# A change to a kernel

A Trainium2 kernel in Tile for eight cores. Each change is traced through the code before it is run; then its result is given, and at the end why.

## The inputs

From the reference program:

~~~python
D_MODEL = 1024
BATCH = 1
SEQ = 1024
DEPTH = 1
EPS = 1e-6
SSM_WIDTH = 512
SSM_GROUP = 16
SSM_GROUPS = SSM_WIDTH // SSM_GROUP
SSM_STATE = 64
DT_MIN = 1e-3
DT_MAX = 1e-1
NSA_HEADS = 8
NSA_KV_HEADS = 2
GQA_RATIO = NSA_HEADS // NSA_KV_HEADS
HEAD_DIM = 64
NSA_WIDTH = NSA_HEADS * HEAD_DIM
KV_WIDTH = NSA_KV_HEADS * HEAD_DIM
CMP_LEN = 32
CMP_STRIDE = 16
CMP_HIDDEN = 256
SLC_LEN = 64
N_SEL = 16
N_LOCAL = 2
WINDOW = 512
Q_BLOCK = 128
BIG = 1e4
REL_BUCKETS = 32
REL_MAX_DIST = 128
D_FF = -(-8 * D_MODEL // (3 * 256)) * 256
IN_SIZES = [SSM_WIDTH, NSA_WIDTH] + [KV_WIDTH] * 6 + [3 * NSA_HEADS, 2 * D_MODEL]
IN_COLS = sum(IN_SIZES)
IN_SPLITS = [int(v) for v in np.cumsum(IN_SIZES)[:-1]]
kernel_name = "hybrid_s5_nsa_gated_block"
~~~

The reference program's inputs, by name, type and shape, before any split over the cores:

~~~text
x: bfloat16 [1, 1024, 1024]
norm_mix_g: bfloat16 [1, 1024]
w_in: bfloat16 [1, 1024, 3864]
ssm_a_re: bfloat16 [1, 32, 64]
ssm_a_im: bfloat16 [1, 32, 64]
ssm_log_dt: bfloat16 [1, 32]
ssm_b_re: bfloat16 [1, 32, 64, 16]
ssm_b_im: bfloat16 [1, 32, 64, 16]
ssm_c_re: bfloat16 [1, 32, 16, 64]
ssm_c_im: bfloat16 [1, 32, 16, 64]
ssm_d: bfloat16 [1, 512]
ssm_w_glu: bfloat16 [1, 512, 512]
w_up_ssm: bfloat16 [1, 512, 1024]
cmp_pos_k: bfloat16 [1, 32, 64]
cmp_pos_v: bfloat16 [1, 32, 64]
cmp_w1_k: bfloat16 [1, 2048, 256]
cmp_w2_k: bfloat16 [1, 256, 64]
cmp_w1_v: bfloat16 [1, 2048, 256]
cmp_w2_v: bfloat16 [1, 256, 64]
rel_bias: bfloat16 [32, 8]
w_up_nsa: bfloat16 [1, 512, 1024]
w_out: bfloat16 [1, 1024, 1024]
norm_ffn_g: bfloat16 [1, 1024]
w_ffn_gate: bfloat16 [1, 1024, 2816]
w_ffn_up: bfloat16 [1, 1024, 2816]
w_ffn_down: bfloat16 [1, 2816, 1024]
norm_final_g: bfloat16 [1024]
~~~

## The kernel

This version passes the check below. Parts that the changes do not touch are left out, as marked.

~~~python
import math
import numpy as np
import ml_dtypes
import concourse.bass as bass
from concourse import mybir, replica_groups
from concourse.replica_groups import PhysicalAddress
BF = mybir.dt.bfloat16
F32 = mybir.dt.float32
AF = mybir.ActivationFunctionType
OP = mybir.AluOpType
AX = mybir.AxisListType
NEG = -1e30
TWO_PI = 2.0 * math.pi
MAGIC = 12582912.0
EPS = 1e-6
GROUPS = [list(range(8))]
SBUF_BYTES = 207 * 1024
S5_BYTES = 52 * 1024
def input_shard_spec():
    a = ("core_a", "core_b", "hbm")
    return {
        "x": (None, a, None),
# ... lines 23 to 37 left out
def _bucket(d):
    n = np.maximum(d, 0)
    nf = np.maximum(n, 1).astype(np.float32)
    large = 16 + (np.log(nf / np.float32(16)) / np.float32(math.log(128 / 16)) * np.float32(16)).astype(np.int32)
    large = np.minimum(large, 31)
    return np.where(n < 16, n, large)
def _onehot(d):
    oh = np.zeros((33, d.size), np.float32)
    b = _bucket(d)
    ok = d >= 0
    oh[b[ok], np.nonzero(ok)[0]] += 1.0
    oh[31, ok] -= 1.0
    oh[32, ~ok] = 1.0
    return oh
def _bf(a):
    return np.ascontiguousarray(a).astype(ml_dtypes.bfloat16)
def kernel(tc, ins, outs):
    nc = tc.nc
    V, S, P, T, D = nc.vector, nc.scalar, nc.gpsimd, nc.tensor, nc.sync
# ... lines 57 to 83 left out
    with (
        tc.sbuf_pool(name="all", bufs=1) as kp,
        tc.tile_pool(name="dram", bufs=1, space=bass.MemoryType.DRAM) as dp,
        tc.psum_pool(name="psb", bufs=2) as pb,
        tc.psum_pool(name="pss", bufs=4) as pss,
    ):
        def big(nm, dt=F32):
            return pb.tile([128, 1024 if dt == F32 else 2048], dt, name=nm, tag="big")
        def sm(nm, dt=F32):
            return pss.tile([128, 512 if dt == F32 else 1024], dt, name=nm, tag="sm")
        plan = {"phase": 0.0, "s5": 0.0}
        arenas = {"main": (0, SBUF_BYTES - S5_BYTES, []), "s5": (SBUF_BYTES - S5_BYTES, SBUF_BYTES, [])}
        def room(shape, dt, arena="main"):
            lo_, hi_, tiles = arenas[arena]
            n = int(np.prod(shape[1:])) * (4 if dt == F32 else 2)
            n = (n + 31) // 32 * 32
            at = lo_
            for lo, hi in sorted((o, o + s_) for o, s_, e_ in tiles if e_ >= plan["s5" if arena == "s5" else "phase"]) + [(hi_, hi_)]:
                if lo - at >= n:
                    return at, n
                at = max(at, hi)
            return None, n
        def sb(shape, dt, nm, end=9, arena="main"):
            off, n = room(shape, dt, arena)
            assert off is not None, (nm, n, plan["phase"])
            arenas[arena][2].append((off, n, end))
            return kp.tile(shape, dt, name=nm, offset=off, tag="at_" + nm, bufs=1)
        def phase(p):
            plan["phase"] = p
# ... lines 113 to 120 left out
        with tc.collective(replica_groups=GROUPS, shared_outs=[t_[:] for t_ in (kk, vv, qq, uq, hg, z, oall)], sems=7) as cc:
            sems = list(cc.sems)
            def exchange(dst, src, **pattern):
                sem = sems.pop(0)
                inc = cc.remote_dma_broadcast_einops(dst, src, remote_sem=sem, **pattern)
                cc.wait_inc(sem, inc, acquire=[dst])
            def a2a(dst, src, pattern):
                exchange(dst, src, rearrange=pattern)
# ... lines 129 to 131 left out
            def bulk(out, in_, depth=2, after=None):
                d_ = D.dma_start(out=out, in_=in_)
                if after is not None:
                    tc.add_manual_dep(d_.ins, after.ins.name, mybir.DependencyInfo(mybir.DependencyClass.Sync, mybir.DependencyReason.DATA), reason="bulk start")
                if len(chain) >= depth:
                    tc.add_manual_dep(d_.ins, chain[-depth].ins.name, mybir.DependencyInfo(mybir.DependencyClass.Sync, mybir.DependencyReason.DATA), reason="bulk chain")
                chain.append(d_)
# ... lines 139 to 150 left out
            CC = sb([64, 256], BF, "CC", 3.9)
# ... lines 152 to 155 left out
            def load_kv(k):
                D.dma_start(out=wkv[:, k:k + 2], in_=wr[:, k:k + 2, 1024:1816])
# ... lines 158 to 199 left out
            def spin(n):
                pz = big("spin")
                for _ in range(n):
                    T.matmul(pz[:, 0:512], zero[:, 0:128], zero[:], start=True, stop=True)
# ... lines 204 to 226 left out
            def rstd_of(src, nm, junk):
                ss = sb([128, 1], F32, "ss_" + nm)
                S.activation(junk, src, AF.Square, accum_out=ss[:])
                ms = sb([128, 1], F32, "ms_" + nm)
                V.tensor_scalar(ms[:], ss[:], 1.0 / 1024, EPS, OP.mult, OP.add)
                r = sb([128, 1], F32, "r_" + nm)
                P.tensor_tensor(r[:], ms[:], mhalf[:], OP.pow)
                return r
            wgr = ins["w_ffn_gate"][0].rearrange("(p k) n -> p k n", k=8)
            wur = ins["w_ffn_up"][0].rearrange("(p k) n -> p k n", k=8)
            wdr = ins["w_ffn_down"][0].rearrange("(m p) n -> p m n", p=128)
            wgu, wdt = [], []
            def load_gu(c, after=None, e0=0, ne=2):
                w_ = 384 if c < 3 else 256
                if e0 == 0:
                    wgu.append(sb([128, 2, 8, w_], BF, "wgu%d" % c, 9, arena="s5"))
                for e in range(e0, ne):
                    bulk(wgu[c][:, e], (wgr, wur)[e][:, :, 384 * c:384 * c + w_], after=after)
                    after = None
            def load_d(c):
                n = 4 if c < 2 else 3
                t_ = sb([128, n, 1024], BF, "wd%d" % c, 9, arena="s5" if c == 0 else "main")
                wdt.append(t_)
                for e in range(0, n, 2):
                    f = min(e + 2, n)
                    bulk(t_[:, e:f], wdr[:, 4 * c + e:4 * c + f])
            def sf(shape, nm, dt=F32):
                return sb(shape, dt, nm, 4, arena="s5")
            s5v = {}
            def s5_setup():
                are, aim = lam[:, 0:4], lam[:, 4:8]
                sh3 = [128, 4, 16]
                def rnd(dst, src, E=V):
                    k_ = sf(list(dst.shape), "rk%d" % rnd.n)
                    rnd.n += 1
                    E.tensor_scalar(k_[:], src, MAGIC, None, OP.add)
                    E.tensor_scalar(k_[:], k_[:], MAGIC, None, OP.subtract)
                    E.tensor_tensor(dst, src, k_[:], OP.subtract)
# ... lines 265 to 279 left out
                tj = sf([128, 4, 128], "tj")
                P.tensor_tensor(tj[:], f8r[:].unsqueeze(2).to_broadcast([128, 4, 128]), jrow.unsqueeze(1).to_broadcast([128, 4, 128]), OP.mult)
                angj = sf([128, 2, 512], "angj")
                tjf = tj[:].rearrange("p g n -> p (g n)")
                mg = sf(sh3, "mg")
                V.tensor_tensor(mg[:], xx[:].unsqueeze(2).to_broadcast(sh3), ncst.unsqueeze(1).to_broadcast(sh3), OP.mult)
                S.activation(mg[:], mg[:], AF.Exp)
                tn = sf(sh3, "tn")
                V.tensor_tensor(tn[:], ft[:].unsqueeze(2).to_broadcast(sh3), ncst.unsqueeze(1).to_broadcast(sh3), OP.mult)
                ang = sf([128, 2, 64], "ang")
                rnd(ang[:, 0], tn[:].rearrange("p g n -> p (g n)"))
# ... lines 291 to 304 left out
                V.tensor_tensor(den[:], den[:], t4[:], OP.add)
                V.reciprocal(den[:], den[:])
                V.tensor_scalar(Bx[0:64].rearrange("p g c -> p (g c)"), Bx[0:64].rearrange("p g c -> p (g c)"), -1.0, None, OP.mult)
                yield
                R_ = sf(sh3, "R_", BF)
                I_ = sf(sh3, "I_", BF)
# ... lines 311 to 313 left out
                cpl = {E: [sf([128, 1024 if E is P else 512], "cpl%d%d" % (n, b), BF) for b in range(2)] for n, E in enumerate((V, P))}
                def cplx(nm, i0, n, a_, b_2, op, E):
                    o = sf([128, 4, n, 16], nm, BF)
                    sh = [128, 4, n, 16]
                    u1, u2 = (c_[:, 0:64 * n].rearrange("p (g n c) -> p g n c", g=4, n=n) for c_ in cpl[E])
                    E.tensor_tensor(u1, R_[:, :, i0:i0 + n].unsqueeze(3).to_broadcast(sh), a_[:].unsqueeze(2).to_broadcast(sh), OP.mult)
                    E.tensor_tensor(u2, I_[:, :, i0:i0 + n].unsqueeze(3).to_broadcast(sh), b_2[:].unsqueeze(2).to_broadcast(sh), OP.mult)
                    E.tensor_tensor(o[:], u1, u2, op)
                    return o
                CB = cplx("CB", 8, 8, Cb, Ca, OP.subtract, P)
                yield
# ... lines 325 to 355 left out
                V.tensor_tensor(qi[:], qi[:], den[:], OP.mult)
                qrb = qr[:].unsqueeze(2).to_broadcast(sh3)
                qib = qi[:].unsqueeze(2).to_broadcast(sh3)
                yield
                bs = sf(sh3, "bs", BF)
# ... lines 361 to 371 left out
                CA = cplx("CA", 0, 16, Ca, Cb, OP.add, P)
                yield
                PB = cplx("PB", 7, 8, bs, bx, OP.add, V)
                yield
                psp = sm("ps_pt", BF)
                PT = sf([128, 8, 128], "PT", BF)
# ... lines 378 to 387 left out
                rho = sf([128, 4, 128], "rho")
                P.tensor_copy(rho[:], mg[:, :, 15:16].to_broadcast([128, 4, 128]))
                P.memset(rho[:, :, 0:1], 0.0)
                s5v.update(rho=rho)
# ... lines 392 to 398 left out
                MT = sf([128, 4, 128], "MT", BF)
                V.tensor_tensor(MT[:], psm[:].rearrange("p (g m) -> p g m", g=4), mask.unsqueeze(1).to_broadcast([128, 4, 128]), OP.mult)
                s5v.update(MT=MT, rho=rho)
                yield
            def s5_run():
# ... lines 404 to 410 left out
                U = sf([128, 4, 128], "U", BF)
# ... lines 412 to 426 left out
                G = sf([128, 512], "G")
# ... lines 428 to 457 left out
            def step(n, gen=setup):
                for _ in range(n):
                    next(gen, None)
            xn = sb([128, 1024], BF, "xn")
            xv = x[:].rearrange("t (p k) -> t k p", k=8)
            gmb = gmix[:].unsqueeze(2).to_broadcast([128, 8, 128])
            psx = sm("ps_xT", BF)
            psv = psx[:].rearrange("p (k t) -> p k t", k=8)
# ... lines 466 to 471 left out
            for hh in range(2):
                sl = slice(4 * hh, 4 * hh + 4)
                V.tensor_tensor(prod[:, sl], psv[:, sl], gmb[:, sl], OP.mult)
                S.copy(hhi[:, sl], prod[:, sl])
            S.activation(xn[:], x[:], AF.Square, accum_out=ss1[:])
            for hh in range(2):
                sl = slice(4 * hh, 4 * hh + 4)
                V.tensor_tensor(hlo[:, sl], prod[:, sl], hhi[:, sl], OP.subtract)
            ms1 = sb([128, 1], F32, "ms1")
            V.tensor_scalar(ms1[:], ss1[:], 1.0 / 1024, EPS, OP.mult, OP.add)
# ... lines 482 to 519 left out
            def q_mm(ks):
                for k in ks:
                    for hl in range(2):
                        T.matmul(pq[:], (hhi, hlo)[hl][:, k], wq[:, k], start=(hl == 0 and k == 0), stop=(hl == 1 and k == 7))
            q_mm(range(4))
            ksend = sb([128, 8, 3, 128], BF, "ksend", 0)
            for g in range(2):
                psk = big("ps_kt%d" % g, BF) if g == 0 else sm("ps_kt%d" % g, BF)
                for t in range(3):
                    T.transpose(psk[:, 128 * t:128 * t + 128], kx[t][:, g], ident)
                ksv = ksend[:, 4 * g:4 * g + 4].rearrange("p r t f -> p r (t f)")
                e_ = V.tensor_copy if g == 0 else S.copy
                e_(ksv, psk[:, 0:384].unsqueeze(1).to_broadcast([128, 4, 384]))
            T.matmul(psr[0:1, 0:368], tab[:], oht[:, 0:368], start=True, stop=True)
            T.matmul(psr[0:1, 512:896], tab[:], oht[:, 368:752], start=True, stop=True)
            rows = sb([1, 752], BF, "rows", 0)
            V.tensor_copy(rows[:, 0:368], psr[0:1, 0:368])
            V.tensor_copy(rows[:, 368:752], psr[0:1, 512:896])
            a2a(kk[:], ksend[:], "R p S t f -> S p R t f")
            step(1)
            q_mm(range(4, 8))
            drow = dp.tile([1, 752], BF, name="drow")
            D.dma_start(out=drow[:], in_=rows[:])
            hk = sb([128, 256], BF, "hk", 4)
            dra = drow[:]
            D.dma_start(out=hk[:], in_=bass.AP(dra.tensor, dra.offset + 368, [[1, 128], [1, 256]]))
            D.dma_start(out=fz[0:16, :], in_=bass.AP(dra.tensor, dra.offset, [[16, 16], [1, 128]]))
            vsend = sb([128, 8, 131], BF, "vsend", 0)
            for t, pp, o_ in ((0, pkv1, 384), (1, pkv2, 128)):
                src = pp[:, o_:o_ + 128].rearrange("p (g c) -> p g c", g=2).unsqueeze(2).to_broadcast([128, 2, 4, 64])
                dst = vsend[:, :, 64 * t:64 * t + 64].rearrange("p (g r) c -> p g r c", g=2)
                if t == 0:
                    V.tensor_scalar(dst, src, r1[:], None, OP.mult)
                else:
                    S.activation(dst, src, AF.Copy, scale=r1[:])
            V.tensor_scalar(vsend[:, :, 128:131], pkv2[:, 256:280].rearrange("p (s c) -> p s c", s=8), r1[:], None, OP.mult)
            V.tensor_scalar(r8[:], r1[:], 0.125, None, OP.mult)
            qx = sb([128, 8, 2, 64], BF, "qx", 0)
            pqv = pq[:].rearrange("p (h c) -> p h c", h=8)
            qsend = sb([128, 8, 128], BF, "qsend", 0)
            pu = sm("ps_u")
            def u_mm(ks):
                for k in ks:
                    T.matmul(pu[:], hhi[:, k], wu_[:, k], start=(k == 0), stop=(k == 7))
            V.tensor_scalar(qx[:, :, 0], pqv, r8[:], None, OP.mult)
            u_mm(range(4))
            for b in range(2):
                hs_ = slice(4 * b, 4 * b + 4)
                V.scalar_tensor_tensor(qx[:, hs_, 1], pqv[:, hs_], r8[:], qx[:, hs_, 0], OP.mult, OP.subtract)
                psq = sm("ps_qt%d" % b, BF)
                for h in range(4):
                    T.transpose(psq[:, 128 * h:128 * h + 128], qx[:, 4 * b + h].rearrange("p a c -> p (a c)"), ident)
                q_last = (S.copy if b == 0 else V.tensor_copy)(qsend[:, hs_].rearrange("p s t -> p (s t)"), psq[:, 0:512])
            a2a(qq[:], qsend[:], "R p S f -> S p R f")
            a2a(vv[:], vsend[:], "R p S f -> S p R f")
            w1_ = D.dma_start(out=w1bd[0:64, :, 0:64], in_=ins["cmp_w1_k"][0].rearrange("(l d) h -> d l h", d=64))
            tc.add_manual_dep(w1_.ins, q_last.ins.name, mybir.DependencyInfo(mybir.DependencyClass.Sync, mybir.DependencyReason.DATA), reason="behind q")
            D.dma_start(out=w1bd[64:128, :, 64:128], in_=ins["cmp_w1_v"][0].rearrange("(l d) h -> d l h", d=64))
            D.dma_start(out=wselt[:], in_=d_w[0:64, :].rearrange("p (g c) -> p g c", g=4))
            w2r = sb([128, 4, 64], BF, "w2r", 4)
            for t, nm in enumerate(["cmp_w2_k", "cmp_w2_v"]):
                D.dma_start(out=w2r[64 * t:64 * t + 64], in_=ins[nm][0].rearrange("(r h) d -> h r d", h=64))
            gsel = sb([128, 2], F32, "gsel", 4)
            d_gs = nc.inline_tensor(np.concatenate([np.tile(np.array([[1.0, 0.0]], np.float32), (4 * 128, 1)),
                                                    np.tile(np.array([[0.0, 1.0]], np.float32), (4 * 128, 1))]), name="c_gsel")
            pid = D.partition_id()
            D.dma_start(out=gsel[:], in_=d_gs[bass.ds(pid * 128, 128), :])
            for b in range(8):
                D.dma_start(out=dvec[16 * b:16 * b + 16, :], in_=ins["ssm_d"][0].rearrange("(g c) -> c g", g=4))
            u_mm(range(4, 8))
            ux = sb([128, 512], BF, "ux", 0)
            S.activation(ux[:], pu[:], AF.Copy, scale=r1[:])
            step(2)
            psut = sm("ps_ut", BF)
            for h in range(8):
                T.transpose(psut[0:64, 128 * h:128 * h + 128], ux[:, 64 * h:64 * h + 64], ident)
            qsw = sb([128, 8, 128], BF, "qsw", 4)
            V.tensor_copy(qsw[0:64], qq[64:128])
            V.tensor_copy(qsw[64:128], qq[0:64])
            step(1)
            S.activation(warm[:], mhalf[:], AF.Exp)
            wbr = []
            for t in range(4):
                t_ = sb([128, 8, 512], BF, "wbr%d" % t, 4)
                for h in range(2):
                    bulk(t_[:, 4 * h:4 * h + 4], wr[:, 4 * h:4 * h + 4, 1816 + 512 * t:1816 + 512 * t + 512], after=q_last if t == 0 else None)
                wbr.append(t_)
            psp_ = sm("ps_pos", BF)
            T.transpose(psp_[:, 0:32], post[:], ident[0:32, 0:32])
            posT = sb([128, 32], BF, "posT", 2)
            V.tensor_copy(posT[:], psp_[:, 0:32])
            phase(1)
            r05 = sb([128, 1], F32, "r05")
            V.tensor_scalar(r05[:], r1[:], 0.5, None, OP.mult)
            gT = sb([128, 4, 512], BF, "gT", 5)
            gat = sb([128, 8, 3], F32, "gat", 4)
            P.tensor_scalar(hid[:], ident, 0.5, None, OP.mult)
            osend = sb([128, 8, 64], BF, "osend", 4)
            sums = sb([128, 8, 3], F32, "sums", 4)
            mx = sb([128, 8, 3], F32, "mx", 4)
            obuf = sb([128, 8, 192], F32, "obuf", 4)
            eP = [sb([128, 1024], BF, "eP%d" % b, 4) for b in range(3)]
            pTs = [sb([128, 1024], BF, "pTs%d" % b, 4) for b in range(3)]
            eC = sb([128, 8, 64], BF, "eC", 4)
            pCT = sb([128, 4, 128], BF, "pCT", 4)
            st = {}
            phase(2.5)
            wglu = sb([128, 4, 512], BF, "wglu", 5)
            bulk(wglu[:], ins["ssm_w_glu"][0].rearrange("(k p) n -> p k n", p=128))
            wus = sb([128, 4, 1024], BF, "wus", 5)
            wun = sb([128, 4, 1024], BF, "wun", 5)
            wout = sb([128, 8, 1024], BF, "wout", 5)
            for t_, nm, n in ((wus, "w_up_ssm", 4), (wun, "w_up_nsa", 4), (wout, "w_out", 8)):
                v_ = ins[nm][0].rearrange("(k p) n -> p k n", p=128)
                for k in range(0, n, 2):
                    bulk(t_[:, k:k + 2], v_[:, k:k + 2])
            def scores(ps, i, t, j0):
                first, second, third = [], [], []
                for b0 in range(j0, i + 1, 4):
                    b1 = min(b0 + 4, i + 1)
                    o = ps[:, 128 * (b0 - j0):128 * (b1 - j0)]
                    bias = []
                    for j in range(b0, b1):
                        oj = ps[:, 128 * (j - j0):128 * (j - j0) + 128]
                        if j == i - 1 and j + 1 < b1:
                            bias.append((ps[:, 128 * (j - j0):128 * (j - j0) + 256], jmat, hk[:, 0:256]))
                        elif j == i - 1:
                            bias.append((oj, jmat, hk[:, 0:128]))
                        elif j == i and j == b0:
                            bias.append((oj, jmat, hk[:, 128:256]))
                        if t == 1 and i - j == 4:
                            bias.append((oj, jmat, h4))
                    first.append((o, qq[:, i], kk[:, b0:b1, t], True, False))
                    second.append((o, qsw[:, i], kk[:, b0:b1, t], False, not bias))
                    third += [b_ + (False, n == len(bias) - 1) for n, b_ in enumerate(bias)]
                for o_, a, b, st_, sp_ in first + second + third:
                    T.matmul(o_, a, b, start=st_, stop=sp_, skip_group_check=True)
            def stage1(u, i, t):
                j0 = 0 if t == 0 else max(0, i - 4)
                n = i + 1 - j0
                ps = big("pS")
                scores(ps, i, t, j0)
                V.tensor_reduce(mx[:, i, t:t + 1], ps[:, 0:128 * n], axis=AX.X, op=OP.max, negate=True)
                st[u] = (ps, j0, n)
            def exps(u, i, t):
                ps, j0, n = st[u]
                S.activation(eP[u % 3][:, 0:128 * n], ps[:, 0:128 * n], AF.Exp, bias=mx[:, i, t:t + 1], accum_out=sums[:, i, t:t + 1])
            def flip(u, i, t):
                ps, j0, n = st[u]
                pt = sm("pT", BF)
                for e in range(n):
                    T.transpose(pt[:, 128 * e:128 * e + 128], eP[u % 3][:, 128 * e:128 * e + 128], ident)
                (S.copy if t == 0 or u < 9 else V.tensor_copy)(pTs[u % 3][:, 0:128 * n], pt[:, 0:128 * n])
            def pv(u, i, t):
                ps, j0, n = st.pop(u)
                if t == 0:
                    st[i, "o"] = sm("pO")
                pO = st[i, "o"]
                for e in range(n):
                    T.matmul(pO[:, 64 * t:64 * t + 64], pTs[u % 3][:, 128 * e:128 * e + 128], vv[:, j0 + e, 64 * t:64 * t + 64], start=(e == 0), stop=(e == n - 1))
                if t == 1 and i > 1:
                    S.copy(obuf[:, i, 0:128], pO[:, 0:128])
            def combine(i0, i1, E=V):
                n = i1 - i0
                sl = sums[:, i0:i1]
                if E != "F":
                    V.tensor_scalar(sl, sl, 1e-30, None, OP.max)
                    V.reciprocal(sl, sl)
                    V.tensor_tensor(sl, sl, gat[:, i0:i1], OP.mult)
                if E == "S":
                    V.tensor_tensor(obuf[:, i0:i1, 128:192], obuf[:, i0:i1, 128:192], sl[:, :, 2:3].to_broadcast([128, n, 64]), OP.mult)
                    return
                if E == "F":
                    for i in range(i0, i1):
                        src = st[i, "o"] if i < 2 else obuf[:, i]
                        a_ = obuf[:, i, 128:192]
                        V.scalar_tensor_tensor(a_, src[:, 0:64], sums[:, i, 0:1], a_, OP.mult, OP.add)
                        st["sent"] = V.scalar_tensor_tensor(osend[:, i], src[:, 64:128], sums[:, i, 1:2], a_, OP.mult, OP.add)
                    return
                ob = obuf[:, i0:i1].rearrange("p i (t c) -> p i t c", t=3)
                E.tensor_tensor(ob, ob, sl.unsqueeze(3).to_broadcast([128, n, 3, 64]), OP.mult)
                E.tensor_tensor(ob[:, :, 0], ob[:, :, 0], ob[:, :, 1], OP.add)
                st["sent"] = E.tensor_tensor(osend[:, i0:i1], ob[:, :, 0], ob[:, :, 2], OP.add)
            def compress():
                psh = sm("ps_hb")
                for _ in range(4):
                    T.matmul(psh[:], zero[:, 0:128], zero[:], start=True, stop=True, skip_group_check=True)
                for l in range(32):
                    T.matmul(psh[:, 0:1], w1bd[:, l], posT[:, l:l + 1], start=(l == 0), stop=(l == 31))
                yield
                hb = sb([128, 1], F32, "hb", 4)
                V.tensor_copy(hb[:], psh[:, 0:1])
                psc = sm("ps_c")
                for l in range(32):
                    T.matmul(psc[:, 64 * (l // 16):64 * (l // 16) + 64], w1bd[:, l], kk[:, :, 2, l % 16:128:16], start=(l % 16 == 0), stop=(l % 16 == 15))
                yield
                hx1 = sb([128, 64], F32, "hx1", 4)
                S.activation(hx1[:], psc[:, 0:64], AF.Identity, bias=hb[:])
                V.tensor_tensor(hx[:, 0:63], psc[:, 65:128], hx1[:, 0:63], OP.add)
                hy = sb([128, 64], F32, "hy", 4)
                V.tensor_tensor(hy[:], hx[:], hx[:], OP.mult)
                V.tensor_scalar(hy[:], hy[:], 0.044715, 1.0, OP.mult, OP.add)
                V.tensor_tensor(hy[:], hy[:], hx[:], OP.mult)
                yield
                S.activation(hy[:], hy[:], AF.Tanh, scale=math.sqrt(2.0 / math.pi))
                V.tensor_scalar(hx[:], hx[:], 0.5, None, OP.mult)
                hs = sb([128, 64], BF, "hs", 4)
                V.scalar_tensor_tensor(hs[:], hy[:], 1.0, hx[:], OP.add, OP.mult)
                exchange(hg[:], hs[:], repeat="R p f -> S p R f")
                yield
            def w2_masks():
                for g in range(2):
                    V.tensor_scalar(w2m[0:64, 4 * g:4 * g + 4, 0:64], w2r[0:64], gsel[0:64, g:g + 1], None, OP.mult)
                    V.tensor_scalar(w2m[0:64, 4 * g:4 * g + 4, 64:128], w2r[0:64], gsel[0:64, g:g + 1], None, OP.mult)
                    V.tensor_scalar(w2m[64:128, 4 * g:4 * g + 4, 128:192], w2r[64:128], gsel[64:128, g:g + 1], None, OP.mult)
                yield
            def cmp_branch():
                yield from compress()
                hgd = sb([128, 8, 2, 64], BF, "hgd", 4)
                V.tensor_copy(hgd[:], hg[:].unsqueeze(2).to_broadcast([128, 8, 2, 64]))
                yield
                psk2 = sm("ps_kc")
                for r in range(8):
                    T.matmul(psk2[:, 0:64], w2m[:, r, 0:128], hg[:, r], start=(r == 0), stop=(r == 7))
                for r in range(8):
                    T.matmul(psk2[:, 64:128], hgd[:, r].rearrange("p a n -> p (a n)"), w2m[:, r, 128:192], start=(r == 0), stop=(r == 7))
                kch = sb([128, 64], BF, "kch", 4)
                V.tensor_copy(kch[:, 0:63], psk2[:, 0:63])
                V.tensor_copy(kct[0:64, 0:63], kch[0:64, 0:63])
                V.tensor_tensor(kct[64:128, 0:63], psk2[64:128, 0:63], kch[64:128, 0:63], OP.subtract)
                V.tensor_copy(vct[0:64, 0], psk2[0:64, 64:128])
                V.tensor_copy(vct[64:128, 1], psk2[64:128, 64:128])
                yield
                pc = sm("pC")
                for i in range(8):
                    o = pc[:, 64 * i:64 * i + 64]
                    T.matmul(o, qq[:, i], kct[:], start=True, stop=False)
                    T.matmul(o, qsw[:, i], kct[:], start=False, stop=False)
                    T.matmul(o, fz[:], selc[:, 56 - 8 * i:120 - 8 * i], start=False, stop=True)
                V.tensor_reduce(mx[:, :, 2], pc[:].rearrange("p (i n) -> p i n", i=8), axis=AX.X, op=OP.max, negate=True)
                V.tensor_scalar(mx[:, :, 2], mx[:, :, 2], 1e20, None, OP.min)
                sc = sb([128, 8, 64], F32, "sc", 4)
                V.tensor_tensor(sc[:], pc[:].rearrange("p (i n) -> p i n", i=8), mx[:, :, 2:3].to_broadcast([128, 8, 64]), OP.add)
                S.activation(eC[:].rearrange("p i n -> p (i n)"), sc[:].rearrange("p i n -> p (i n)"), AF.Exp)
                yield
                ptc = sm("pTc", BF)
                for i in range(4):
                    T.transpose(ptc[:, 128 * i:128 * i + 128], eC[:, 2 * i:2 * i + 2].rearrange("p a n -> p (a n)"), ident)
                V.tensor_copy(pCT[:].rearrange("p a n -> p (a n)"), ptc[:, 0:512])
                yield
                V.tensor_reduce(sums[:, :, 2], eC[:], axis=AX.X, op=OP.add)
                poc = sm("pOc")
                for i in range(8):
                    T.matmul(poc[:, 64 * i:64 * i + 64], pCT[:, i // 2], vct[:, i % 2], start=True, stop=True)
                S.copy(obuf[:, :, 128:192], poc[:].rearrange("p (i c) -> p i c", i=8))
                yield
            def tok_t(src, nm, copy=None):
                p_ = sm("pt_" + nm, BF)
                o = sb([128, 4, 128], BF, nm, 9)
                for k in range(4):
                    T.transpose(p_[:, 128 * k:128 * k + 128], src[:, 128 * k:128 * k + 128], ident)
                (copy or V.tensor_copy)(o[:].rearrange("p k t -> p (k t)"), p_[:, 0:512])
                return o
            ztl = {}
            def nsa_gates():
                S.activation(gat[:, :, 2:3], vv[:, :, 128:129], AF.Tanh, scale=0.5)
                S.activation(gat[:, :, 0:2], vv[:, :, 129:131], AF.Tanh, scale=0.5)
                V.tensor_scalar(gat[:], gat[:], 0.5, 0.5, OP.mult, OP.add)
                yield
            def z_tail():
                zT = tok_t(z[:].rearrange("p r f -> p (r f)"), "zT")
                yield
                pgl = big("pgl")
                for m in range(4):
                    for k in range(4):
                        T.matmul(pgl[:, 128 * m:128 * m + 128], wglu[:, k, 128 * m:128 * m + 128], zT[:, k], start=(k == 0), stop=(k == 3))
                gl = sb([128, 512], BF, "gl", 9)
                yield
                S.activation(gl[:], pgl[:, 0:512], AF.Tanh, scale=0.5)
                yield
                z2 = sb([128, 4, 128], BF, "z2", 9)
                V.scalar_tensor_tensor(z2[:].rearrange("p k t -> p (k t)"), gl[:], 1.0, zT[:].rearrange("p k t -> p (k t)"), OP.add, OP.mult)
                yield
                ta = sb([128, 2, 512], BF, "ta", 9)
                tb_ = sb([128, 2, 512], BF, "tb_", 9)
                for n in range(2):
                    pa = big("pa")
                    for k in range(4):
                        T.matmul(pa[:, 0:512], z2[:, k], wus[:, k, 512 * n:512 * n + 512], start=(k == 0), stop=(k == 3))
                    V.scalar_tensor_tensor(ta[:, n], gT[:, n], 1.0, pa[:, 0:512], OP.add, OP.mult)
                    yield
                ztl.update(ta=ta, tb_=tb_)
            def gates():
                for qd in range(4):
                    pg = sm("pg")
                    for h in range(2):
                        for k in range(4 * h, 4 * h + 4):
                            T.matmul(pg[:], hhi[:, k], wbr[qd][:, k], start=(k == 0), stop=(k == 7))
                        if h == 1:
                            S.activation(gT[:, qd], pg[:], AF.Tanh, scale=r05[:])
                        yield
            def send_u():
                step(2)
                usend = sb([64, 8, 128], BF, "usend", 0)
                psutv = psut[0:64, :].rearrange("p (s t) -> p s t", s=8)
                S.copy(usend[:, 0:4], psutv[:, 0:4])
                u_last = S.copy(usend[:, 4:8], psutv[:, 4:8])
                a2a(uq[:], usend[:], "R p S f -> S p R f")
                step(1)
            units = [(i, t) for i in (7, 3, 6, 2, 5, 4, 1, 0) for t in range(2)]
            gens = {"s": setup, "r": s5_run(), "c": cmp_branch(), "g": gates(), "z": z_tail(), "a": nsa_gates(), "w": w2_masks()}
            plan_it = ['', 's c', 'c s', 'r w a', 'r', 's c', 'r g c', 'g', 'r g c', 'r c g', 'r c g', 'r g c', 'g c', 'z', '', 'zz', '', 'z', '']
            mid_it = {17: [(1, 2, "F")]}
            nu = len(units)
            for u in range(nu + 3):
                if u < nu:
                    stage1(u, *units[u])
                if 0 <= u - 2 < nu:
                    flip(u - 2, *units[u - 2])
                if u < nu:
                    exps(u, *units[u])
                if u == 1:
                    send_u()
                for g in mid_it.get(u, ()):
                    if isinstance(g, str):
                        next(gens[g], None)
                    else:
                        combine(*g)
                if u >= 3:
                    pv(u - 3, *units[u - 3])
                for g in plan_it[u].replace(" ", ""):
                    next(gens[g], None)
                for i0, i1, e_ in {12: [(5, 8, P)], 13: [(2, 4, P)], 15: [(4, 5, "S"), (4, 5, "F")], 16: [(0, 2, "S")], 18: [(0, 1, "F")]}.get(u, ()):
                    combine(i0, i1, e_)
            a2a(oall[:], osend[:], "R p S f -> S p R f")
            for g in 'gzzz':
                next(gens[g], None)
            phase(4.5)
            load_gu(1, after=st["sent"])
            load_gu(2)
            load_gu(3)
            load_d(0)
            load_d(1)
            load_d(2)
            gfin = sb([128, 1024], BF, "gfin", 9)
            D.dma_start(out=gfin[:], in_=bass.AP(ins["norm_final_g"], 0, [[0, 128], [1, 1024]]))
            hTx = sb([128, 8, 128], BF, "hTx")
            part = sb([128, 1024], BF, "part")
            gffn32 = sb([128, 8], F32, "gffn32")
            P.tensor_copy(gffn32[:], gffn[:])
            fin = [sb([128, 1024], BF, "fin%d" % r) for r in range(7)]
            for t_ in fin:
                P.memset(t_[:], 0.0)
            order.__exit__(None, None, None)
        phase(5)
        with tc.collective(replica_groups=GROUPS, shared_outs=[hTx[:], part[:]] + [t_[:] for t_ in fin], sems=9) as c2:
            order = tc.manual_schedule(engines={mybir.EngineType.PE, mybir.EngineType.DVE, mybir.EngineType.Activation, mybir.EngineType.Pool})
            order.__enter__()
            ta, tb_ = (ztl[n] for n in ("ta", "tb_"))
            tT = sb([128, 8, 128], BF, "tT", 9)
            ptt = [sm("ptt%d" % n) for n in range(2)]
            p_ = sm("pt_oT", BF)
            oT = sb([128, 4, 128], BF, "oT", 9)
            for k in range(4):
                T.transpose(p_[:, 128 * k:128 * k + 128], oall[:].rearrange("p r f -> p (r f)")[:, 128 * k:128 * k + 128], ident)
            S.copy(oT[:, 0:2].rearrange("p k t -> p (k t)"), p_[:, 0:256])
            V.tensor_copy(oT[:, 2:4].rearrange("p k t -> p (k t)"), p_[:, 256:512])
            for n in range(2):
                for k in range(4):
                    T.matmul(ptt[n][:, 128 * k:128 * k + 128], ta[:, n, 128 * k:128 * k + 128], hid[:], start=(k == 0), stop=False, skip_group_check=True)
            pn = [sm("pn%d" % n) for n in range(2)]
            def nsa_up(n, ks):
                for k in ks:
                    T.matmul(pn[n][:], oT[:, k], wun[:, k, 512 * n:512 * n + 512], start=(k == 0), stop=(k == 3))
            def gated(n):
                for c in (slice(0, 256), slice(256, 512)):
                    V.scalar_tensor_tensor(tb_[:, n, c], gT[:, 2 + n, c], 1.0, pn[n][:, c], OP.add, OP.mult)
            def mix(n):
                for k in range(4):
                    T.matmul(ptt[n][:, 128 * k:128 * k + 128], tb_[:, n, 128 * k:128 * k + 128], ident, start=False, stop=(k == 3), skip_group_check=True)
                for half in range(2):
                    S.copy(tT[:, 4 * n + 2 * half:4 * n + 2 * half + 2].rearrange("p k t -> p (k t)"), ptt[n][:, 256 * half:256 * half + 256])
            nsa_up(0, range(4))
            gated(0)
            nsa_up(1, range(3))
            mix(0)
            nsa_up(1, range(3, 4))
            gated(1)
            pw = []
            x1 = sb([128, 1024], F32, "x1", 9)
            ss2 = sb([128, 3], F32, "ss2")
            x1b = sb([128, 1024], BF, "x1b", 9)
            for n, k0, k1 in ((0, 0, 4), (1, 0, 4), (2, 0, 4), (0, 4, 8), (1, 4, 8), (2, 4, 8)):
                h_ = slice(*((0, 512), (512, 768), (768, 1024))[n])
                w_ = h_.stop - h_.start
                if k0 == 0:
                    pw.append(sm("pw%d" % n) if n else big("pw0"))
                if (n, k0) == (1, 0):
                    mix(1)
                for k in range(k0, k1):
                    T.matmul(pw[n][:, 0:w_], tT[:, k], wout[:, k, h_], start=(k == 0), stop=(k == 7))
                if k1 == 8:
                    V.scalar_tensor_tensor(x1[:, h_], pw[n][:, 0:w_], 0.5, x[:, h_], OP.mult, OP.add)
                    if n < 2:
                        S.activation(xn[:, h_], x1[:, h_], AF.Square, scale=1.0 / 32, accum_out=ss2[:, n:n + 1])
                    if n == 0:
                        P.tensor_copy(x1b[:, h_], x1[:, h_])
            spin(8)
            V.tensor_tensor_reduce(xn[:, h_], x1[:, h_], x1[:, h_], 1.0 / 1024, EPS, OP.mult, OP.add, ss2[:, 2:3])
            ms2 = sb([128, 1], F32, "ms2")
            r2 = sb([128, 1], F32, "r2")
            V.tensor_scalar(ms2[:], ss2[:, 2:3], ss2[:, 0:1], ss2[:, 1:2], OP.add, OP.add)
            V.tensor_copy(x1b[:, 512:1024], x1[:, 512:1024])
            P.tensor_tensor(r2[:], ms2[:], mhalf[:], OP.pow)
            dg2 = sb([128, 128], BF, "dg2", 9)
            V.tensor_scalar(dg2[:], ident, r2[:], None, OP.mult)
            h2v = x1b[:].rearrange("t (p k) -> t k p", k=8)
            hT2 = sb([128, 8, 128], BF, "hT2", 9)
            ps2 = [sm("ps_h2%d" % hh) for hh in range(2)]
            for hh in range(2):
                for k in range(4):
                    T.matmul(ps2[hh][:, 128 * k:128 * k + 128], h2v[:, 4 * hh + k], dg2[:], start=(k == 0), stop=(k == 3), skip_group_check=True)
                if hh == 0:
                    for k in range(4):
                        S.activation(hT2[:, k], ps2[0][:, 128 * k:128 * k + 128], AF.Copy, scale=gffn32[:, k:k + 1])
                else:
                    V.tensor_tensor(hT2[:, 4:8], ps2[1][:, 0:512].rearrange("p (k t) -> p k t", k=4),
                                    gffn[:, 4:8].unsqueeze(2).to_broadcast([128, 4, 128]), OP.mult)
            order.__exit__(None, None, None)
            def to_peer(dst, src, sem):
                for arm in tc.SwitchCoreId([mybir.EngineType.Pool], n=128):
                    to = replica_groups.get_hbm_peer(arm.pa)
                    c2.remote_dma(dst, src, remote_sem=c2.sems[sem], pid=to.peer_pid, routing_id=to.peer_routing_id, dma_engine_mask=to.peer_dma_mask)
                c2.wait_inc(c2.sems[sem], 16, acquire=[dst])
            to_peer(hTx[:], hT2[:], 0)
            act = [sb([128, 11, 128], BF, "act%d" % b, 9) for b in range(2)]
            def gate_up(src, dst):
                for m0 in range(0, 11, 2):
                    nb = min(2, 11 - m0)
                    pf = sm("pf")
                    todo = [(e, b, k) for e in range(2) for b in range(nb) for k in range(8)]
                    if src is hT2 and m0 == 0:
                        todo = [(e, b, k) for k in (0, 1, 2, 4, 5, 6, 7, 3) for e in range(2) for b in range(2)]
                    for n_, (e, b, k) in enumerate(todo):
                        m = m0 + b
                        T.matmul(pf[:, 256 * e + 128 * b:256 * e + 128 * b + 128], wgu[m // 3][:, e, k, 128 * (m % 3):128 * (m % 3) + 128], src[:, k],
                                 start=(n_ == 0), stop=(n_ == len(todo) - 1), skip_group_check=True)
                    w_ = 128 * nb
                    tg = tgs[(m0 // 2) % 2]
                    t2 = t2s[(m0 // 2) % 2]
                    S.activation(tg[:, 0:w_], pf[:, 0:w_], AF.Tanh, scale=0.5)
                    V.scalar_tensor_tensor(t2[:, 0:w_], tg[:, 0:w_], 1.0, pf[:, 0:w_], OP.add, OP.mult)
                    V.tensor_tensor(dst[:, m0:m0 + nb].rearrange("p m t -> p (m t)"), t2[:, 0:w_], pf[:, 256:256 + w_], OP.mult)
            PIECES = [(0, 512), (512, 896), (896, 1024)]
            def down(a_, pieces):
                pd = []
                for n, (c0, c1) in enumerate(pieces):
                    pd.append(sm("pd%d" % n))
                    for m in range(11):
                        T.matmul(pd[n][:, 0:c1 - c0], a_[:, m], wdt[m // 4][:, m % 4, c0:c1], start=(m == 0), stop=(m == 10))
                return pd
            tgs = [sb([128, 256], F32, "tg%d" % b) for b in range(2)]
            t2s = [sb([128, 256], F32, "t2_%d" % b) for b in range(2)]
            gate_up(hT2, act[0])
            gate_up(hTx, act[1])
            pdx = down(act[1], [(0, 512), (512, 1024)])
            psend = sb([128, 1024], BF, "psend")
            S.activation(psend[:, 0:512], pdx[0][:], AF.Copy, scale=0.5)
            V.tensor_scalar(psend[:, 512:1024], pdx[1][:], 0.5, None, OP.mult)
            to_peer(part[:], psend[:], 1)
            pd = down(act[0], PIECES)
            x2 = sb([128, 1024], F32, "x2", 9)
            ss3 = sb([128, 3], F32, "ss3")
            xg = sb([128, 1024], F32, "xg", 9)
            for n in range(2):
                h_ = slice(512 * n, 512 * n + 512)
                V.tensor_tensor(x1[:, h_], x1[:, h_], part[:, h_], OP.add)
            ms3 = sb([128, 1], F32, "ms3")
            r3 = sb([128, 1], F32, "r3")
            for n in range(3):
                h_ = slice(*PIECES[n])
                V.scalar_tensor_tensor(x2[:, h_], pd[n][:, 0:h_.stop - h_.start], 0.5, x1[:, h_], OP.mult, OP.add)
                if n < 2:
                    S.activation(xn[:, h_], x2[:, h_], AF.Square, scale=1.0 / 32, accum_out=ss3[:, n:n + 1])
                else:
                    V.tensor_tensor_reduce(xn[:, h_], x2[:, h_], x2[:, h_], 1.0 / 1024, EPS, OP.mult, OP.add, ss3[:, 2:3])
                    V.tensor_scalar(ms3[:], ss3[:, 2:3], ss3[:, 0:1], ss3[:, 1:2], OP.add, OP.add)
                    P.tensor_tensor(r3[:], ms3[:], mhalf[:], OP.pow)
                (P if n == 1 else V).tensor_tensor(xg[:, h_], x2[:, h_], gfin[:, h_], OP.mult)
            yo = sb([128, 1024], BF, "yo", 9)
            V.tensor_scalar(yo[:, 0:640], xg[:, 0:640], r3[:], None, OP.mult)
            S.activation(yo[:, 640:1024], xg[:, 640:1024], AF.Copy, scale=r3[:])
            for arm in tc.SwitchCoreId([mybir.EngineType.Pool], n=256):
# ... lines 1013 to 1022 left out
        D.dma_start(out=outs[0][0, 0:128], in_=yo[:])
# ... lines 1024 to 1026 left out
~~~

## The check

Each version is built for the chip and then run in the instruction-level simulator with its race detector on. The run must end, and the outputs must be finite and agree with the reference within bounds. A version can fail by a data race, a semaphore race, a deadlock, NaN or inf, wrong values, a read of memory that it has not written, or a refusal by the build. The simulator fills memory that was never written with NaN and refuses most reads of bytes that still belong to an earlier tile. Tile gives a tile its slot at its first write; tiles of one tag take their slots in the order in which the code first writes them, while other ready work may be reordered; a deadlock over slots is found when the kernel is built.

## Change 1, to the kernel above

~~~diff
--- before.py
+++ after.py
@@ -682,14 +682,18 @@
             def combine(i0, i1, E=V):
                 n = i1 - i0
                 sl = sums[:, i0:i1]
-                if E != "F":
-                    V.tensor_scalar(sl, sl, 1e-30, None, OP.max)
-                    V.reciprocal(sl, sl)
-                    V.tensor_tensor(sl, sl, gat[:, i0:i1], OP.mult)
-                if E == "S":
+                if E not in ("F", "F4", "A"):
+                    P.tensor_tensor(sl, gat[:, i0:i1], sl, OP.divide)
+                if E in ("S", "D"):
+                    if E == "D":
+                        return
                     V.tensor_tensor(obuf[:, i0:i1, 128:192], obuf[:, i0:i1, 128:192], sl[:, :, 2:3].to_broadcast([128, n, 64]), OP.mult)
                     return
-                if E == "F":
+                if E == "A":
+                    E = P
+                if E == "F4":
+                    V.tensor_tensor(obuf[:, i0:i1, 128:192], obuf[:, i0:i1, 128:192], sl[:, :, 2:3].to_broadcast([128, n, 64]), OP.mult)
+                if E in ("F", "F4"):
                     for i in range(i0, i1):
                         src = st[i, "o"] if i < 2 else obuf[:, i]
                         a_ = obuf[:, i, 128:192]
@@ -768,6 +772,7 @@
                 V.tensor_copy(pCT[:].rearrange("p a n -> p (a n)"), ptc[:, 0:512])
                 yield
                 V.tensor_reduce(sums[:, :, 2], eC[:], axis=AX.X, op=OP.add)
+                V.tensor_scalar(sums[:, :, 2], sums[:, :, 2], 1e-30, None, OP.max)
                 poc = sm("pOc")
                 for i in range(8):
                     T.matmul(poc[:, 64 * i:64 * i + 64], pCT[:, i // 2], vct[:, i % 2], start=True, stop=True)
@@ -849,7 +854,7 @@
                     pv(u - 3, *units[u - 3])
                 for g in plan_it[u].replace(" ", ""):
                     next(gens[g], None)
-                for i0, i1, e_ in {12: [(5, 8, P)], 13: [(2, 4, P)], 15: [(4, 5, "S"), (4, 5, "F")], 16: [(0, 2, "S")], 18: [(0, 1, "F")]}.get(u, ()):
+                for i0, i1, e_ in {12: [(5, 8, P)], 15: [(2, 5, "D"), (0, 2, "S"), (2, 4, "A"), (4, 5, "F4")], 18: [(0, 1, "F")]}.get(u, ()):
                     combine(i0, i1, e_)
             a2a(oall[:], osend[:], "R p S f -> S p R f")
             for g in 'gzzz':
~~~

### Trace

1. The diff, in order.
- `combine`, head: the three V lines (max with 1e-30, reciprocal, multiply by `gat`) become one `P.tensor_tensor(sl, gat[:, i0:i1], sl, OP.divide)`, skipped for "F", "F4" and "A". Buffers: `sums` and `gat`, both F32 [128, 8, 3] in SBUF.
- `combine`, modes: "D" returns after the divide. "A" sets `E = P` without a divide. "F4" scales `obuf[:, i0:i1, 128:192]`, then runs the "F" loop.
- `cmp_branch`: a V max with 1e-30 on `sums[:, :, 2]`, in place.
- Schedule: u=12 keeps (5,8,P). u=13 and u=16 lose their calls. u=15 has (2,5,"D"), (0,2,"S"), (2,4,"A"), (4,5,"F4"). u=18 keeps (0,1,"F"). `mid_it` keeps (1,2,"F") at u=17.
- No pool tag, PSUM tile, semaphore or allocation is added.

2. The divide operands. For (5,8) the shapes are out [128,3,3], in0 `gat[:, 5:8]` [128,3,3] and in1 `sl` [128,3,3]; for (2,5) also [128,3,3], and for (0,2) [128,2,3]. All are F32 and all are in SBUF, so the Trainium skill's rule that GpSimd has no PSUM access is met. The output coincides exactly with in1 element for element, so no shifted overlap arises. Operand order gives gat / sums, which equals the old reciprocal times gat. Is `divide` accepted on this engine? The same engine already executes `P.tensor_tensor(r2[:], ms2[:], mhalf[:], OP.pow)`, which shows a tensor-tensor ALU op beyond plain arithmetic there, but it does not prove divide. The Trainium skill does not say; this stays a small residual.

3. Who writes `gat` before the divide? `nsa_gates` runs in one `next` at u=3 ('r w a'): two S tanh writes cover columns 2 and 0:2, and then V maps them to 0.5*t+0.5. The first divide is at u=12. Closed by `V.tensor_scalar(gat[:], gat[:], 0.5, 0.5, ...)`, which precedes it and is tracked by Tile.

4. Who writes `sums[:, :, 2]` before u=12? The 'c' letters of `plan_it` fall at u = 1, 2, 5, 6, 8, 9, 10, 11, 12: nine. The yields in `cmp_branch` are four from `compress`, then after `hgd`, after `vct`, after `eC`, after `pCT`, and after `obuf`: nine. So the ninth `next`, at u=12, runs the reduce, the new max, the `poc` matmuls and `S.copy(obuf[:, :, 128:192], ...)`. The plan loop at u=12 stands before the combine loop, so (5,8,P) divides a reduced and clamped column. It closes with no trip to spare.

5. Who writes columns 0 and 1 of `sums`? `exps(u)` writes `sums[:, i, t]` in trip u. Units are (7,0),(7,1),(3,0),(3,1),(6,0),(6,1),(2,0),(2,1),(5,0),(5,1),(4,0),(4,1),(1,0),(1,1),(0,0),(0,1).
- Rows 5 to 7: last is unit 9, so u=9, before u=12.
- Rows 2 to 4: last is unit 11, so u=11, before u=15.
- Rows 0 and 1: last is unit 15, so u=15. `exps(u, *units[u])` stands above the combine loop in that same trip, so (0,2,"S"), moved forward from u=16, still follows the final write. The P divide waits on S through the tracked tile.

6. Does the missing max on columns 0 and 1 admit a zero divisor? `mx` is the negated maximum over exactly the columns that `exps` reads (`0:128*n` of the same `ps`). The largest element gives exp(0) = 1 and the others add non-negative amounts, so the sum is about 1 or more. The old max was idle there. Column 2 can be zero: a wholly masked row has -max near 1e30, cut to 1e20 by `OP.min`, so every exp is 0. The new V max raises that sum to 1e-30. Then gat / 1e-30 is at most about 1e30, finite in fp32, and it meets an `obuf` of 0, giving 0. NaN is closed by the added line in `cmp_branch`.

7. Is any row divided twice or never? Rows 5, 6, 7: (5,8,P). Rows 2, 3, 4: (2,5,"D"). Rows 0, 1: (0,2,"S"). "A", "F4" and "F" skip the divide. The tuple `("F", "F4", "A")` does not contain the engine object P, so (5,8,P) does divide. Each row is normalised once.

8. Mode bodies at u=15. "D" enters `if E in ("S", "D")` and returns after the divide, touching no `obuf`. "S" scales rows 0 and 1 of `obuf` columns 128:192 by `sl[:, :, 2:3]`; these were written at u=12 by `S.copy`. "A" falls through both string tests with `E = P`, scales all three branches of rows 2 and 3 and sums them into `osend[:, 2:4]`. `obuf` columns 0:128 of row 2 come from `pv(7)` at u=10 and of row 3 from `pv(3)` at u=6. "F4" handles row 4: V scales column block 2, then the loop adds `src[:, 0:64]` times `sums[:, 4, 0:1]` and the second branch. `src` is `obuf[:, 4]` since 4 ≥ 2, written by `pv(11)` at u=14. All of this matches the old arithmetic.

9. The tails. (1,2,"F") at u=17 reads `st[1, "o"]`, complete after `pv(13)` at u=16, and `sums[:, 1]`, divided at u=15. (0,1,"F") at u=18 follows `pv(15)` of that trip. Row 0 and row 1 third-branch values are scaled by "S" exactly once, since "F" does not scale again. `osend` rows 5-7, 2-3, 4, 1, 0 are all written before `a2a(oall[:], osend[:], ...)`.

10. Cross-engine order. Could V read `sums` before P has written it? The V reads at u=15, 17 and 18 follow the P divides in program order on one tracked tile, so Tile places the waits. P then P on the same `sums` rows: the Trainium skill warns that consecutive Pool instructions are not a barrier between Q7 cores when partitions differ. Here each core reads the partitions it wrote, since all operands start at partition 0 with 128 rows, so that hazard does not arise. In `cmp_branch`, V reduces into strided `sums[:, :, 2]` and V maxes the same bytes; the skill says a same-engine read-after-write needs a semaphore, which is Tile's automatic work.

11. Deadlock. Could V waiting on P form a loop? The P divide waits only on earlier S and V writes; the V multiply waits on that divide. Every new edge points backwards in code order, and the `sm` and `big` tiles are requested in the same order as before. `pO` of rows 0 and 1 is still released by the unmoved "F" calls, so no slot is held longer by order.

12. `st["sent"]` is set by "A" on P, then overwritten by the "F4", (1,2) and (0,1) calls; the last is the V instruction at u=18, so `load_gu(1, after=st["sent"])` hangs on the same final write.

13. Weighing. No row, column or order is lost. The riskiest new access is the (0,2) divide at u=15 over sums whose last element is written in that trip; it closes by `exps(u, *units[u])` standing above the combine loop. The remaining doubt is builder acceptance of `OP.divide` on Pool, which no printed line refutes. The forecast is a pass.

Verdict before the run: it passes the check (chance of passing: 88 in 100).

### Result

The version was refused by the build.

~~~text
AssertionError: tensor_tensor on nc.gpsimd: divide with in0 dt.float32, in1 dt.float32 and out dt.float32 has no Pool-engine datapath: with a floating-point out the Pool engine runs only pow, or add, subtract and mult on floating-point inputs (neuron-cc: NCC_IBIR766 "the Pool engine only supports pow/add/subtract/mult for float TensorTensor", or NCC_IXCG966 / NCC_IXCG083 when in0 is a 32- or 64-bit integer); use nc.vector.tensor_tensor
~~~

## Trying a fix

The build refuses `divide` as a Pool `tensor_tensor` with a dt.float32 output: there Pool runs only pow, add, subtract and mult. The added line `P.tensor_tensor(sl, gat[:, i0:i1], sl, OP.divide)` is that instruction, with `gat`, `sums` and the output all F32. It is first issued at u=12 by (5, 8, P), and every later divide would be refused too. Steps 2 and 13 left this open; the `OP.pow` line quoted in step 2 is one of the permitted forms and gave no support for divide. A repair has to form gat / sums from operations each engine has. `V.reciprocal` followed by a Pool `mult` does so, keeps the final multiply on Pool and leaves the clamp confined to column 2. No other printed line uses `OP.divide`.

~~~diff
--- before.py
+++ after.py
@@ -684,5 +684,6 @@
                 sl = sums[:, i0:i1]
                 if E not in ("F", "F4", "A"):
-                    P.tensor_tensor(sl, gat[:, i0:i1], sl, OP.divide)
+                    V.reciprocal(sl, sl)
+                    P.tensor_tensor(sl, sl, gat[:, i0:i1], OP.mult)
                 if E in ("S", "D"):
                     if E == "D":
~~~

Both operations already occur in the passing kernel: the reciprocal on these same F32 slices, the F32 multiply on Pool in the weighting of `obuf`. Sums are positive before each reciprocal, since columns 0 and 1 hold about 1 or more and column 2 is clamped at u=12. The new order is V, then P, then the readers, all tracked and backwards in code order, with no new tile or slot. The remaining risk is a later fault hidden by the build refusal, which looks small. Chance of passing: 93 in 100.

The patched version passed the check.

The run confirms that the build accepts the reciprocal and the Pool multiply, and that results, races and order pass in the simulator; the patched version was not run on a chip. The patch cures the fault for the check. It gives up the single divide and puts one of the three removed V instructions back, while the max stays out and the multiply stays on Pool. No other printed line needs mending.

## Why change 1 failed

In a `tensor_tensor`, an operation is legal for an engine and a dtype together, and the builder's own message is the source of that rule. Before the change these lines were protected by their engine and form: all three steps of the normalisation, the clamp, `V.reciprocal(sl, sl)` and the multiply by `gat`, ran on `nc.vector`, so Pool was never asked for a quotient.

On a chip. The build refuses this version, so no program exists and nothing reaches a chip.

The trace in hindsight. Step 2 went wrong. It asked "Is `divide` accepted on this engine?", noted that `OP.pow` on `P` "does not prove divide", and then left the point as "a small residual". Step 13 repeated this as "no printed line refutes" it and forecast a pass, so the absence of a contrary line was treated as support.

Pointers were in the code: the edit moved work off `nc.vector`, where it had been reciprocal plus mult, and no other printed `P.tensor_tensor` uses `OP.divide`. That does not prove a refusal, but it called for the engine's operation list.

The counts in steps 4, 5 and 7 hold on recounting: nine `c` letters in `plan_it` against nine yields in `cmp_branch`, the last write of each `sums` row, and one normalisation per row. The patched version keeps that schedule and passed with it.

To carry over. When an edit moves a float `tensor_tensor` to `nc.gpsimd`, check its ALU operation against what Pool supports: pow, add, subtract and mult, but not divide. A different operation already running on that engine does not settle it.
